# A change to a kernel

A Trainium2 kernel in raw Bass. Each change is traced through the code before it is run; then its result is given, and at the end why.

## The inputs

From the reference program:

~~~python
D_MODEL = 1024
BATCH = 1
SEQ = 1024
DEPTH = 2
GRID_W = 64
CTX_LEN = 256
N_MIXERS = 2
MIXER_MLA = 0
MIXER_CONV = 1
N_HEADS = 8
QK_NOPE = 128
QK_ROPE = 64
V_HEAD = 128
Q_LORA = 256
KV_LORA = 128
CONV_W = 3
D_FF = ((8 * D_MODEL + 3 * 256 - 1) // (3 * 256)) * 256
ROPE_THETA = 10000.0
NORM_EPS = 1e-6
Q_BLOCK = 128
ATTN_SCALE = 1.0 / math.sqrt(QK_NOPE + QK_ROPE)
N_MLA_LAYERS = (DEPTH + N_MIXERS - 1) // N_MIXERS
N_CONV_LAYERS = DEPTH // N_MIXERS
kernel_name = "hybrid_mla_shortconv_dit_block"
_drawn_inputs = setup_inputs
def setup_inputs(seed: int = 0) -> dict:
    key = jax.random.key(seed)
    ks = jax.random.split(key, 24)
    f32 = jnp.float32
    def nrm(k, shape, scale):
        return jax.random.normal(k, shape, f32) * scale
    def gain(k, shape):
        return 1.0 + 0.02 * jax.random.normal(k, shape, f32)
    d = D_MODEL
    return {
        "x": nrm(ks[0], (BATCH, SEQ, d), 1.0),
        "c": nrm(ks[1], (BATCH, d), 1.0),
        "ctx": nrm(ks[2], (BATCH, CTX_LEN, d), 1.0),
        "c_ctx": nrm(ks[3], (d,), 1.0),
        "ada_w": nrm(ks[4], (DEPTH, d, 6 * d), 0.5 * d ** -0.5),
        "ada_b": nrm(ks[5], (DEPTH, 6 * d), 0.02),
        "norm_mix": gain(ks[6], (DEPTH, d)),
        "norm_ffn": gain(ks[7], (DEPTH, d)),
        "mla_w_dq": nrm(ks[8], (N_MLA_LAYERS, d, Q_LORA), d ** -0.5),
        "mla_q_norm": gain(ks[9], (N_MLA_LAYERS, Q_LORA)),
        "mla_w_uq": nrm(ks[10], (N_MLA_LAYERS, Q_LORA, N_HEADS * (QK_NOPE + QK_ROPE)), Q_LORA ** -0.5),
        "mla_w_dkv": nrm(ks[11], (N_MLA_LAYERS, d, KV_LORA + QK_ROPE), d ** -0.5),
        "mla_kv_norm": gain(ks[12], (N_MLA_LAYERS, KV_LORA)),
        "mla_w_ukv": nrm(ks[13], (N_MLA_LAYERS, KV_LORA, N_HEADS * (QK_NOPE + V_HEAD)), KV_LORA ** -0.5),
        "mla_w_o": nrm(ks[14], (N_MLA_LAYERS, N_HEADS * V_HEAD, d), (N_HEADS * V_HEAD) ** -0.5),
        "conv_w_in": nrm(ks[15], (N_CONV_LAYERS, d, 3 * d), d ** -0.5),
        "conv_w": nrm(ks[16], (N_CONV_LAYERS, CONV_W, d), CONV_W ** -0.5),
        "conv_w_out": nrm(ks[17], (N_CONV_LAYERS, d, d), d ** -0.5),
        "ffn_w_gate": nrm(ks[18], (DEPTH, d, D_FF), d ** -0.5),
        "ffn_w_up": nrm(ks[19], (DEPTH, d, D_FF), d ** -0.5),
        "ffn_w_down": nrm(ks[20], (DEPTH, D_FF, d), D_FF ** -0.5),
        "final_norm": gain(ks[21], (d,)),
    }
def setup_inputs(seed=0):
    import zlib
    import numpy as np
    out = dict(_drawn_inputs(seed))
    spreads = {}
    factors = {'ctx': 6.91,
     'norm_mix': 4.946,
     'norm_ffn': 6.331,
     'mla_q_norm': 8.0,
     'mla_kv_norm': 8.0,
     'final_norm': 2.752}
    for name, (base, spread) in spreads.items():
        noise = np.random.default_rng([zlib.crc32(name.encode()), seed]).standard_normal(out[name].shape)
        drawn = base * np.exp(spread * noise) if base else spread * noise
        out[name] = __import__('jax').numpy.asarray(drawn.astype(out[name].dtype))
    for name, factor in factors.items():
        out[name] = (out[name] * factor).astype(out[name].dtype)
    return out
~~~

## The kernel

This version passes the check below. Parts that the changes do not touch are left out, as marked.

~~~python
from collections import defaultdict
from contextlib import ExitStack
import numpy as np
import concourse.bass as bass
from concourse import mybir
F32 = mybir.dt.float32
F32R = mybir.dt.float32r
ALU = mybir.AluOpType
ACT = mybir.ActivationFunctionType
AX_X = mybir.AxisListType.X
P = 128
D = 1024
T = 1024
TC = 256
TK = T + TC
KD = D // P
HT = 512
# ... lines 18 to 22 left out
FFN_BLOCKS = FF // (2 * P)
CONV_BLOCKS = D // (2 * P)
EPS = 1e-6
SCALE = float(1.0 / np.sqrt(NOPE + ROPE))
KT = TK // P
# ... lines 28 to 38 left out
class Counts:
    def __init__(self):
        self.n, self.i, self.per, self.start = defaultdict(int), None, {}, {}
    def add(self, name, k=1):
        self.n[name] += k
    def at(self, name, back=0):
        v = self.n[name] - back
        per = self.per.get(name, 0) if self.i is not None else 0
# ... lines 47 to 49 left out
    def leave(self, passes):
        for name, v in list(self.n.items()):
            rise = v - self.start.get(name, 0)
            assert rise == self.per.get(name, 0), (name, rise)
            self.n[name] = self.start.get(name, 0) + rise * passes
        self.i = None
RING_KINDS = ("T", "OH", "B", "W", "R", "Q")
SPLIT_KINDS = {"T", "W", "Q"}
QUERY_STAGE = (("W", 0), ("R", 0), ("R", 1), ("Q", 0), ("Q", 1))
FOLLOW_AT = {4: ("W", 0), 6: ("Q", 0), 8: ("Q", 1)}
NORM_AT = {4: 0, 8: 1, 12: 2}
MOD_AT = {5: 0, 7: 1}
MOD_LAST = {1: (2, 0), 3: (2, 1), 5: (3, 0), 7: (3, 1)}
PARTS_AT = {6: (0,), 7: (1,), 8: (2,), 9: (3,), 0: (4,), 1: (5, 6), 2: (7,), 3: (8,), 4: (9, 10), 5: (11,)}
EXP_AT = {9: 0, 2: 1, 4: 2, 6: 3}
EARLY_PARTS = 4
def group_script(gb, last):
    out = []
    def scores(k):
        group = gb + 2 if k >= 6 else gb + 1
        if last and group > 3:
            return
        for n in PARTS_AT[k]:
            out.append(("S", group, n))
            if n % 3 == 2:
                out.append(("M", group, n // 3))
    for k in range(KT):
        if k > 0:
            out.append(("PV", gb, k))
        group, at = (gb, k + 2) if k + 2 < KT else (gb + 1, k + 2 - KT)
        if not (last and group > 3):
            out.append(("T", group, at))
        if k in EXP_AT:
            group = gb + 2 if k == 9 else gb + 1
            if not (last and group > 3):
                out.append(("X", group, EXP_AT[k]))
        scores(k)
        if k == 0:
            out.append(("PV", gb, 0))
        if k == 1:
            out.append(("OH", gb, 0))
        if k == 4:
            out.append(("B", gb, 0))
        if k == 2:
            out.append(("V", gb, 0))
        if gb % 2 == 1 and not last:
            if k == 1:
                out.append(("HW", gb, 0))
            if pair_leads(gb) and 4 <= k <= 8:
                out.append((QUERY_STAGE[k - 4][0], gb, QUERY_STAGE[k - 4][1]))
            if not pair_leads(gb) and k in FOLLOW_AT:
                out.append((FOLLOW_AT[k][0], gb, FOLLOW_AT[k][1]))
        if gb % 2 == 0 and not (last and gb == 2):
            if k == 3:
                out.append(("UV", gb, 0))
            if k in (0, 4):
                out.append(("F", gb, k // 4))
    return out
def head_parity(gb):
    return 0 if gb % 4 in (1, 2) else 1
def pair_leads(gb):
    return head_parity(gb) == 0
PRE_ITEMS = [("HW", -3, 0), ("UV", -3, 0), ("W", -3, 0), ("R", -3, 0), ("Q", -3, 0)]
FIRST_ITEMS = ([item for n in range(9) for item in
                [("S", 0, n)] + ([("M", 0, n // 3)] if n % 3 == 2 else [])
                + ([("X", 0, n // 3 - 1)] if n % 3 == 0 and n else [])]
               + [("R", -3, 1), ("S", 0, 9), ("S", 0, 10), ("X", 0, 2), ("HW", -1, 0), ("Q", -3, 1), ("S", 0, 11),
                  ("W", -1, 0), ("F", -3, 1), ("M", 0, 3), ("X", 0, 3), ("Q", -1, 0),
                  ("Q", -1, 1)]
               + [("S", 1, 0), ("S", 1, 1), ("S", 1, 2), ("M", 1, 0), ("T", 0, 0), ("X", 1, 0), ("S", 1, 3),
                  ("T", 0, 1)])
# ... lines 121 to 123 left out
def ring_items(items):
    return [item for item in items if item[0] in RING_KINDS]
def value_parity(gb):
    return 1 if gb in (0, 3) else 0
J_XA, J_CTX, J_XB, J_QA, J_KVC, J_KVA, J_KVB, J_QB, J_MIX = range(9)
def job_cols(j):
    return TC if j in (J_CTX, J_KVC) else HT
def job_n(j):
    return {J_KVC: KVL, J_KVA: KVL, J_KVB: KVL, J_QA: QL, J_QB: QL}.get(j, D)
# ... lines 133 to 141 left out
GATES = [mod_col(0, GATE1), mod_col(0, GATE2), mod_col(1, GATE1), mod_col(1, GATE2)]
A, B = 0, 1
# ... lines 144 to 161 left out
        out.extend(((phase, blk, name, f), at, slot) for name, f, at, slot in tiles)
# ... lines 163 to 173 left out
WINO = FFN_BLOCKS - 1
# ... lines 175 to 192 left out
def at_first(s):
    return s % WINO == 0
def at_end(s):
    return s % WINO == WINO - 1
# ... lines 197 to 210 left out
def corner_gl(s, corner):
    return (GL_F0 if s < WINO else GL_F1) + 4 * (s % WINO + 1) + corner_at(s, corner)
def sum_n(s, mat, name):
    return 8 * s + 4 * mat + SUMS.index(name) + 1
def down_at(s):
    return (D_F0 if s < WINO else D_F1) + 2 * (s % WINO)
TILES = tile_stream()
TILE_N = {key: n for n, (key, _, _) in enumerate(TILES)}
# ... lines 219 to 227 left out
UNITS = ((A, 0), (A, 1), (B, 0), (B, 1))
PAIR_A = [(f, k) for k in range(KD - 2) for f in range(2)] + [(f, k) for f in range(2) for k in range(KD - 2, KD)]
PAIR_B = [(0, 0), (0, 1), (0, 2), (1, 0)] + [(f, k - 2 * f) for k in range(3, KD) for f in (1, 0)] + [(1, KD - 2), (1, KD - 1)]
CONV_E = (("c", A, 0), ("x", A, 0), ("b", A, 0), ("c", A, 1), ("x", A, 1), ("b", A, 1),
          ("c", B, 0), ("x", B, 0), ("c", B, 1), ("x", B, 1), ("b", B, 0), ("b", B, 1))
E_AT = {key: n for n, key in enumerate(CONV_E)}
CS_AT = {key: n for n, key in enumerate(key for key in CONV_E if key[0] != "x")}
ZM_AT = {key: n for n, key in enumerate(key for key in CONV_E if key[0] == "x")}
N_F0_MOD = 6 * KD
ROWS_OF = {s: range(6 * s - 6, 6 * s) for s in range(1, WINO - 1)}
CONV_FIRST = (("c", 0), ("x", 0), ("b", 0), ("c", 1), ("x", 1), ("b", 1))
CONV_SLOT = {("c", 0): 0, ("x", 0): 1, ("b", 0): 6, ("c", 1): 2, ("x", 1): 3, ("b", 1): 7}
PASSES = HEADS // 2 - 1
QT = HT // 2
QUARTER = (slice(HT, HT + QT), slice(HT + QT, T))
PART = (slice(0, QT), slice(QT, HT))
def last_bank(m):
    return 4 + m if m < 4 else m - 4
def last_n(q, m):
    return KD * q + m + 1
RING_FIRST = len(ring_items(PRE_ITEMS + FIRST_ITEMS))
RING_PASS = len(ring_items([item for gb in range(4) for item in group_script(gb, False)]))
RING_LAST = len(ring_items([item for gb in range(4) for item in group_script(gb, True)]))
LAST_QUERY = RING_FIRST + PASSES * RING_PASS - 1
RING_ALL = RING_FIRST + PASSES * RING_PASS + RING_LAST + 1
PREP = {(1, 1): ("wo", 0), (1, 3): ("wo", 1), (1, 4): ("o", 0, A), (1, 6): ("o", 1, A),
        (1, 8): ("o", 2, A), (1, 9): ("o", 3, A), (2, 1): ("wo", 2), (2, 6): ("wo", 3), (3, 3): ("o", 0, B), (3, 4): ("o", 1, B), (3, 5): ("o", 2, B), (3, 6): ("o", 3, B)}
PREP_LOW = {((2, 7) if what == ("wo", 3) else at): what for at, what in PREP.items()}
def build(nc, x_t, ctx_t, cc, c_row, ada_pe, ada_rows, vec, consts, rope, head_w, stream, out_t):
    ctx = ExitStack()
    base = (nc.sbuf_base + 31) // 32 * 32
    def sb(name, shape, dt, at):
        assert base + at + 4 * int(np.prod(shape)) <= nc.sbuf_usable_end, name
        return nc.alloc_sbuf_tensor_at(name, [P, *shape], dt, offset=base + at)
# ... lines 262 to 265 left out
    mods = sb("mods", [96], F32, 1024)
# ... lines 267 to 291 left out
    x0_hi = [sb(f"x0{half}_hi", [KD, HT], F32R, H0 + 16384 * n) for n, half in enumerate("ab")]
# ... lines 293 to 297 left out
    qn_hi, qn_lo = pair("qn", [QK, T], K0 + 20480)
    tab = sb("tab", [2, T], F32, K0 + 36864)
# ... lines 300 to 318 left out
    X0 = W1 + 8192
    ctx_sb, ctx_lo = sb("ctx_sb", [KD, TC], F32, X0), sb("ctx_lo", [KD, TC], F32R, X0)
    ctx_hi = sb("ctx_hi", [KD, TC], F32R, W1)
    kvf = sb("kvf", [TK], F32, X0)
    bias_row = sb("bias_row", [HT], F32, X0 + 9216)
    cond = sb("cond", [KD, COND], F32, X0 + 11264)
    one_col = sb("one_col", [COND], F32, X0 + 12288)
    sq4 = [sq[0], sq[1], rstd[1], rsb[1]]
    pbuf = sb("pbuf", [8, TK], F32, A0)
    tok_hi, tok_lo = pair("tok", [KT, P], A0 + 40960)
    olat_hi, olat_lo = pair("olat", [HT], A0 + 51200)
    qa = [pair(f"qa{p}", [T], A0 + 55296 + 12288 * p) for p in range(2)]
    qr = [sb(f"qr{p}", [T], F32R, A0 + 55296 + 12288 * p + 8192) for p in range(2)]
# ... lines 332 to 335 left out
    ones_r = sb("ones_r", [P], F32R, X0 + 11264)
    rinv_hi, rinv_lo = sb("rinv_hi", [4], F32R, X0 + 11776), sb("rinv_lo", [4], F32, X0 + 11808)
    inv_rows = sb("inv_rows", [HT], F32, Q0 + 10240)
    assert Q0 + 12288 <= W1
    olat = sb("olat", [HT], F32, X0 + 9216)
    hraw = sb("hraw", [HW + P], F32, W1)
    hw_hi, hw_lo = pair("hw", [HW], W1 + 3072)
    wa_hi, wa_lo = pair("wa", [QK, P], X0 + 5120)
    uv = [pair(f"uv{p}", [P], X0 + 7168 + 1024 * p) for p in range(2)]
    x = sb("x", [KD, T], F32, K0)
    h = sb("h_hi", [KD, T], F32R, B0), sb("h_lo", [KD, T], F32R, H0 + 2048)
# ... lines 347 to 349 left out
    g_hi, g_lo = pair("g", [2, T], G0)
    G1 = G0 + 16384
    ab = [sb(f"ab{k}", [HT], F32, G1 + 2048 * k) for k in range(2)]
    assert G1 + 4096 <= R0 + 8192, (G1, R0)
    row_f = sb("row_f", [D], F32, X0 + 8192)
    mod_raw_f = sb("mod_raw_f", [D], F32, G1)
    sq_a = [sb(f"sq_a{k}", [HT], F32, X0 + 8192 + 2048 * k) for k in range(2)]
    acc_a = sb("acc_a", [HT], F32, N0)
    bsb = [sb(f"bsb{f}", [HT], F32, X0 + 2048 * f) for f in range(2)]
    zb = [sb(f"zb{f}", [T + 2], F32, X0 + 4096 + 4128 * f) for f in range(2)]
    op_hi, op_lo = sb("op_hi", [4, HT], F32R, N0), sb("op_lo", [4, HT], F32R, N0 + 8192)
    op_full = sb("op_full", [4, HT], F32, N0 + 8192)
    w_hi_f, w_lo_f = sb("w_hi_f", [8, D], F32, K0 + 32768), sb("w_lo_f", [8, D], F32, K0 + 65536)
    g_full = [sb("g_full0", [2, T], F32, G0), sb("g_full1", [2, T], F32, G0 + 8192)]
    rq = sb("rq", [4, D], F32, W1)
    part_u = [sb("part_ug", [HT], F32, G1 + 4096), sb("part_uu", [HT], F32, H0)]
    o_hi = {(0, A): sb("o_hi0a", [4, HT], F32R, Q0), (0, B): sb("o_hi0b", [4, HT], F32R, X0),
            (1, A): sb("o_hi1a", [4, HT], F32R, B0), (1, B): sb("o_hi1b", [4, HT], F32R, A0 + 55296)}
    def slabs(t, at):
        return t[:, at:at + 2, :].rearrange("p s (q n) -> p (s q) n", n=HT)
    halves = (slice(0, HT), slice(HT, T))
    b_full = (slabs(w_hi_f, 6), slabs(w_lo_f, 6))
    operand_b = {"B11": (h[0][:, 0:KH, halves[A]], h[1][:, 0:KH, halves[A]]),
                 "B21": (h[0][:, KH:KD, halves[A]], h[1][:, KH:KD, halves[A]]),
# ... lines 374 to 386 left out
    ps = ctx.enter_context(nc.psum_tensor("ps", [P, 8, 512], F32))
    flat = ps[:].rearrange("p b n -> p (b n)")
    def sem(name):
        return ctx.enter_context(nc.semaphore("s_" + name))
    in_small, in_ctx, in_tab, in_row = (sem(n) for n in ("in_small", "in_ctx", "in_tab", "in_row"))
    in_x = [sem(f"in_x{k}") for k in range(KD)]
    in_xh = [[sem(f"in_x{half}{n}") for n in range(2)] for half in "ab"]
    in_ada = [sem(f"in_ada{k}") for k in range(8)]
    in_raw = [sem("in_raw0"), sem("in_raw1")]
    in_pw = [sem(f"in_pw{n}") for n in range(PRO_TILES)]
    x_top, sw_top, sw_low, shift_set, bias_mm, kv_t, q_t, q_first = (
        sem(n) for n in "x_top sw_top sw_low shift_set bias_mm kv_t q_t q_first".split())
    ada_row_a, ada_row_v, ada_sel, bias_row_set, bias_sel, bias_set, x_sq, sq_mm, sq_row = (
        sem(n) for n in "ada_row_a ada_row_v ada_sel bias_row_set bias_sel bias_set x_sq sq_mm sq_row".split())
    in_mod = [sem("in_mod0"), sem("in_mod1")]
    in_head, out_done = sem("in_head"), sem("out_done")
    in_modf = sem("in_modf")
    const_set, silu_done, ada_mm, mod_set, mod_p, mod_c, mod_out, mod_used, sv_set = (
        sem(n) for n in "const_set silu_done ada_mm mod_set mod_p mod_c mod_out mod_used sv_set".split())
    sqd, sqa, st_sum, st_sd, st_dg, st_bc, st_rs, n_lo = (
        sem(n) for n in "sqd sqa st_sum st_sd st_dg st_bc st_rs n_lo".split())
    t_hi, t_lo, pj, dn, xe = (sem(n) for n in ("t_hi", "t_lo", "pj", "dn", "xe"))
    kv_sq, q_sq, kr_t, kr_sh, kr_rot, kv_done, kr_done, q_done, tok_t, tok_h, tok_done = (
        sem(n) for n in "kv_sq q_sq kr_t kr_sh kr_rot kv_done kr_done q_done tok_t tok_h tok_done".split())
    hw_h, hw_l, uv_h, uv_l, rg, ra, rd, s_mm, mx, ex, ri, pv, ol_r, ol_l, q_sh, q_rot, q_ready = (
        sem(n) for n in "hw_h hw_l uv_h uv_l rg ra rd s_mm mx ex ri pv ol_r ol_l q_sh q_rot q_ready".split())
    o_h, sil, gm, cs, zm, gl, fin = (sem(n) for n in ("o_h", "sil", "gm", "cs", "zm", "gl", "fin"))
    v = sem("v")
    wait_end = sem("wait_end")
    in_q = [sem(f"in_q{n}") for n in range(4)]
    in_dn = [sem("in_dn0"), sem("in_dn1")]
    op_h, op_l, op_sum, prod = sem("op_h"), sem("op_l"), sem("op_sum"), sem("prod")
    b_sum, b_h, b_l, b_set = sem("b_sum"), sem("b_h"), sem("b_l"), sem("b_set")
    part_1, part_in, corner_act, corner_full, corner_top, dn_h, dn_l = (
        sem(n) for n in "part_1 part_in corner_act corner_full corner_top dn_h dn_l".split())
    in_cv, cv_h, cv_l = [sem(f"in_cv{n}") for n in range(6)], sem("cv_h"), sem("cv_l")
    warmed, sv_ctx, sel_set = sem("warmed"), sem("sv_ctx"), sem("sel_set")
    gp = sem("gp")
    modf_c = sem("modf_c")
    h_mul, h_top = sem("h_mul"), sem("h_top")
    sq_end, fin_a, fin_p = sem("sq_end"), sem("fin_a"), sem("fin_p")
    dn_q, xe_q = sem("dn_q"), sem("xe_q")
    sq_last = [tmp[0], tmp[1], ab[0], ab[1]]
    HALF = (slice(0, HT), slice(HT, T))
    ALL = slice(None)
    def acc_of(j):
        if j == J_XB:
            return rstd[0]
        if j in (J_MIX + 2, J_MIX + 6):
# ... lines 436 to 449 left out
    def k_cols(t, first, end, k):
        return t[:, first:end, k * P:(k + 1) * P]
# ... lines 452 to 461 left out
    def out_bank(d, m):
        return m % 4 if d < D_OUT + 2 else 4 + m % 4
# ... lines 464 to 475 left out
    def part_w(s, mat):
        return ab[mat][:] if at_end(s) else g_full[mat][:, CORNER_F["C21"], HALF[A]]
# ... lines 478 to 483 left out
    def _(sp):
# ... lines 485 to 576 left out
        sp.wait_ge(dn, 8 * (D_OUT + 1) + 8)
# ... lines 578 to 583 left out
        def down_in(s):
            at = f0_at if s < WINO else f1_at
            sp.wait_ge(dn, 8 * (down_at(s) + 2))
            for f in range(2):
                sp.dma_start(w_lo_f[:, 4 + f, :], stream[at(6 * (s % WINO + 1) + 4 + f)]).then_inc(in_dn[f], 16)
# ... lines 589 to 614 left out
        sp.wait_ge(dn, 8 * D_F0)
# ... lines 616 to 619 left out
        for free, names in (("S2", (("c", 0), ("x", 0))), ("S3", (("b", 0), ("b", 1))), ("A22", (("c", 1), ("x", 1)))):
            sp.wait_ge(prod, product_n(WINO - 1, UP, free) + 1)
# ... lines 622 to 625 left out
        sp.wait_ge(op_l, product_n(WINO - 1, GATE, "S4") + 1)
# ... lines 627 to 631 left out
        for m in range(KD):
            sp.wait_ge(fin, m + 1)
            sp.dma_start(out_t[m * P:(m + 1) * P, HALF[A]], x[:, m, HALF[A]]).then_inc(out_done, 16)
# ... lines 635 to 643 left out
    def _(pe):
# ... lines 645 to 807 left out
        def query_item(kind, k):
# ... lines 809 to 820 left out
            else:
                pe.wait_ge(rd, C.at("rd", C.n["rd"] - turned["W"]))
# ... lines 823 to 826 left out
        def out_part(d, m):
# ... lines 828 to 832 left out
            if place >= 4 and not (d == 2 and m < 4):
                pe.wait_ge(xe, place - 3)
# ... lines 835 to 843 left out
            last.then_inc(dn, 1)
# ... lines 845 to 849 left out
        def item(kind, gb, k, last_pass=False):
            if kind == "S":
                return scores_part(gb, k)
            if kind == "T":
                if k == 0:
                    pe.wait_ge(ex, C.at("ex", C.n["ex"] - tiles_done[gb]))
                bank = ring("T")
# ... lines 857 to 861 left out
            elif kind == "PV":
                if last_pass and gb == 3 and k >= 1 and k <= KD:
# ... lines 864 to 868 left out
                mm3(ps[:, 7, :], (tok_hi, tok_lo), (ALL, k, ALL), (pt_hi, pt_lo),
                    (ALL, (10 * gb + k) % 4, ALL), k == 0, k == KT - 1).then_inc(pv, 1)
            elif kind == "OH":
# ... lines 872 to 874 left out
            elif kind == "B":
# ... lines 876 to 882 left out
            elif kind in ("W", "R", "Q"):
                query_item(kind, k)
        def group(gb, last_pass):
            for kind, group_n, k in group_script(gb, last_pass):
                item(kind, group_n, k, last_pass)
        def enter_groups():
# ... lines 889 to 891 left out
            turned["W"] = 0
        turned["W"] = 0
        pe.wait_ge(bias_set, 1)
        item("W", -3, 0)
# ... lines 896 to 900 left out
        item("R", -3, 0)
        job_sum(J_KVB)
        item("Q", -3, 0)
# ... lines 904 to 910 left out
        for b in TOK_ORDER:
            for t in range(min(4, KT - 4 * b)):
# ... lines 913 to 917 left out
        for entry in FIRST_ITEMS:
            if entry == ("R", -3, 1):
# ... lines 920 to 935 left out
            for gb in range(4):
                group(gb, False)
            C.leave(PASSES)
        enter_groups()
        for gb in range(4):
            group(gb, True)
        def bank_free(d, m):
            if 8 * d + m >= 4:
                pe.wait_ge(xe, 8 * d + m - 3)
        def down(d, slots, g, cols):
            for m in range(KD):
                bank_free(d, m)
                for f, slot in enumerate(slots):
                    last = mm3(ps[:, 4 + m % 4, :], (w_hi, w_lo), (ALL, slot, slice(m * P, (m + 1) * P)),
                               g, (ALL, f, cols), f == 0, f == len(slots) - 1)
                last.then_inc(dn, 1)
        def down_late(d, g_at, sum_of, bcast_of):
            for f in range(2):
# ... lines 954 to 956 left out
                for m in range(4):
# ... lines 958 to 961 left out
                    if f == 1:
                        last.then_inc(dn, 1)
                        if sum_of is not None and m == 2:
                            job_bcast(bcast_of)
            for m in range(4, KD):
# ... lines 967 to 970 left out
                last.then_inc(dn, 1)
        def inner(phase, half, turn, order, job_at=()):
# ... lines 973 to 989 left out
        def one_product(s, mat, name, job=None):
            n = product_n(s, mat, name)
            pe.wait_ge(op_l, n + 1)
            if at_first(s) and name in ("S2", "S3", "S1", "A22"):
                pe.wait_ge(b_l, 4 * (s // WINO) + ("S2", "S3", "S1", "A22").index(name) + 1)
# ... lines 995 to 1001 left out
        def bank_read(s, mat, name):
# ... lines 1003 to 1009 left out
            elif at_first(s):
                phase = "f0" if s < WINO else "f1"
# ... lines 1012 to 1018 left out
        def down_of(d, half):
            for m in range(KD):
# ... lines 1021 to 1024 left out
                last.then_inc(dn, 1)
        def down_end(s, d, half, corners):
            for at, corner in enumerate(corners):
                f = CORNER_F[corner]
                pe.wait_ge(gl, corner_gl(s, corner))
                for m in range(4):
# ... lines 1031 to 1034 left out
                    if at == 1:
                        last.then_inc(dn, 1)
            for m in range(4, KD):
# ... lines 1038 to 1041 left out
                last.then_inc(dn, 1)
# ... lines 1043 to 1095 left out
        def wino_block(s, job_a):
            d_was = down_at(s)
            phase = "f0" if s < WINO else "f1"
            products(s, (GATE, "A11"), (GATE, "A12"))
            if at_first(s):
                tiles_ready(phase, 0, "down", 1)
                pe.wait_ge(gl, (GL_F0 if s < WINO else GL_F1) + 2)
# ... lines 1103 to 1127 left out
            if at_first(s):
                pe.wait_ge(gl, (GL_F0 if s < WINO else GL_F1) + 4)
# ... lines 1130 to 1138 left out
        def conv(turn, job_b, job_a):
            for blk in range(CONV_BLOCKS):
                first, end = blk == 0, blk == CONV_BLOCKS - 1
                for e, (name, half, f) in enumerate(CONV_E):
                    tiles_ready("conv", blk, name, f)
                    if e >= 4 or not first:
                        was, at = (blk, e - 4) if e >= 4 else (blk - 1, e + 8)
                        if CONV_E[at][0] == "x":
                            pe.wait_ge(zm, conv_zm(was, *CONV_E[at][1:]))
                        else:
                            pe.wait_ge(cs, conv_cs(was, *CONV_E[at]))
                    elif e == 0:
                        pe.wait_ge(part_in, read_n(WINO - 1, "C12", UP))
# ... lines 1152 to 1186 left out
    def _(act):
# ... lines 1188 to 1215 left out
        def squares_tops(j, of, first=0, end=KD):
# ... lines 1217 to 1279 left out
        def prepare(what, n, half=None):
# ... lines 1281 to 1298 left out
        def item(kind, gb, k, group_n=0):
            if kind == "X":
                exp_tile(gb, k)
            elif kind in RING_KINDS:
                ring_out(kind, k, gb, head_parity(gb), group_n)
            elif kind == "HW":
                head_hi(gb)
            elif kind == "UV":
                value_hi(head_parity(gb))
        def group(gb, last_pass, group_n):
            for kind, turn, k in group_script(gb, last_pass):
                item(kind, turn, k, group_n)
                if kind == "PV":
                    if last_pass and (gb, k) in PREP:
                        prepare(*PREP[gb, k])
        def mods_to_place(i):
            C.add("mod_p", 8)
            act.wait_ge(mod_p, C.at("mod_p"))
            copy(cols_of(mods, i * 8 + N_PE_MOD, 8), mod_new[:]).then_inc(mod_out, 1)
# ... lines 1318 to 1344 left out
        kv_squares(J_KVC, T, 1, 1)
# ... lines 1346 to 1348 left out
        item("W", -3, 0)
# ... lines 1350 to 1356 left out
        item("R", -3, 0)
        job_sqrt(J_KVB)
        item("Q", -3, 0)
# ... lines 1360 to 1364 left out
        for at, b in enumerate(TOK_ORDER):
            n = min(4, KT - 4 * b)
# ... lines 1367 to 1381 left out
                group(gb, False, i * 4 + gb)
            mods_to_place(i)
            C.leave(passes)
        for gb in range(4):
            group(gb, True, 4 * passes + gb)
        mods_to_place(passes)
        def squares_of(j, d, m):
            act.wait_ge(xe, 8 * d + m + 1)
            squares(j, m, x[:, m, HALF[j % 2]], HT)
        def h_top_of(turn, half, k):
            shift, _ = AFTER[turn]
            act.wait_ge(h_mul, KD * (2 * turn + half) + k + 1)
            nc.scalar.activation(h[0][:, k, HALF[half]], tmp[k % 2][:], ACT.Identity,
                                 bias=mods[:, shift + k:shift + k + 1], scale=1.0).then_inc(h_top, 1)
        def silu_of(phase, blk, unit):
# ... lines 1397 to 1400 left out
        def h_full_of(turn, k):
            shift, _ = AFTER[turn]
            act.wait_ge(h_mul, KD * (2 * turn + B) + k + 1)
            nc.scalar.activation(b_full[k // KH][:, k % KH, :], tmp[k % 2][:], ACT.Identity,
                                 bias=mods[:, shift + k:shift + k + 1], scale=1.0).then_inc(b_set, 1)
# ... lines 1406 to 1429 left out
            act.wait_ge(prod, product_n(s, mat, "A11") + 1)
            if s > 0:
                act.wait_ge(part_in, read_n(s - 1, "C12", mat))
            copy(part_u[mat][:], ps[:, product_bank(s, mat, "A11"), :]).then_inc(part_1, 1)
        def down_top(s, f):
            act.wait_ge(in_dn[f], 16 * (s + 1))
            copy(w_hi[:, 4 + f, :], w_lo_f[:, 4 + f, :]).then_inc(dn_h, 1)
        def wino_block(s, jobs_a):
            phase = "f0" if s < WINO else "f1"
            part_copy(s, GATE)
            if not at_first(s):
                corner_split(s - 1, "C12")
                operand_top(s, 2)
                operand_top(s, 3)
            operand_top(s, 4)
            operand_top(s, 5)
            if at_first(s):
                b_top(phase, "T1")
            corner_gate(s, "C11")
            part_copy(s, UP)
            operand_top(s, 6)
            operand_top(s, 7)
            corner_split(s, "C11")
# ... lines 1453 to 1470 left out
        def wino_end(s, jobs_a):
# ... lines 1472 to 1480 left out
            if s < WINO:
                for n in range(2):
                    conv_top(n)
            for m in range(KD):
                squares_of(jobs_a, down_at(s) + 2, m)
# ... lines 1486 to 1490 left out
        def conv_top(n):
            slot = CONV_SLOT[CONV_FIRST[n]]
            act.wait_ge(in_cv[n], 16)
            act.wait_ge(prod, product_n(WINO - 1, UP, "S2" if n < 2 else "S1") + 1)
            copy(w_hi[:, slot, :], w_lo_f[:, slot, :]).then_inc(cv_h, 1)
        def ffn_wino(phase, turn, d_before, jobs_b, jobs_a):
            s0 = 0 if phase == "f0" else WINO
            job_sqrt(jobs_b)
            for f in range(2):
                top(phase, 0, "down", f, (dn, 8 * d_before + 8))
# ... lines 1501 to 1515 left out
            for s in range(s0, s0 + WINO):
                wino_block(s, jobs_a)
        def conv_start(turn, jobs_b):
            d = down_at(WINO - 1) + 3
            for k in range(KD):
                h_top_of(turn, A, k)
# ... lines 1522 to 1529 left out
        def squares_last(q, first, end):
            for m in range(first, end):
# ... lines 1532 to 1566 left out
        def gate_out(blk, name, half, f):
            act.wait_ge(pj, conv_pj(blk, name, half, f))
            if name == "c":
                if half == B:
                    act.wait_ge(zm, conv_zm(blk, A, f))
# ... lines 1572 to 1583 left out
        def conv(turn, jobs_b, jobs_a):
            for blk in range(CONV_BLOCKS):
                first, end = blk == 0, blk == CONV_BLOCKS - 1
# ... lines 1587 to 1640 left out
        act.wait_ge(dn, 8 * (D_OUT + 1) + 8)
# ... lines 1642 to 1665 left out
    def _(dve):
# ... lines 1667 to 1767 left out
        def ring_lo(kind, k, gb, par):
# ... lines 1769 to 1774 left out
            if kind == "R":
                dve.sem_inc(wait_end, 1)
            if kind == "W":
                lo_part(wa_lo[:].rearrange("p k n -> p (k n)"), ps[:, bank, 0:QK * P],
                        wa_hi[:].rearrange("p k n -> p (k n)")).then_inc(rd, 1)
            elif kind == "R":
                nc.vector.stream_shuffle(qsh[k][:], qsb[k][:], MASK16).then_inc(q_sh, 1)
            elif kind == "T":
# ... lines 1783 to 1786 left out
        def rope_done(k, par, first):
# ... lines 1788 to 1795 left out
                last.then_inc(q_first, 1)
            elif k == 0:
                own(last)
            else:
                last.then_inc(q_ready, 1)
        def to_x(d, m, gate):
            half = d % 2
            dve.wait_ge(dn, 8 * d + m + 1)
            if d < 2:
                dve.wait_ge(in_x[m], 16)
            nc.vector.scalar_tensor_tensor(out=x[:, m, HALF[half]], in0=ps[:, out_bank(d, m), :],
                                           scalar=mods[:, gate + m:gate + m + 1], in1=x[:, m, HALF[half]],
                                           op0=ALU.mult, op1=ALU.add).then_inc(xe, 1)
        def low(phase, blk, name, f):
# ... lines 1810 to 1817 left out
        def prepare(what, n, half=None):
# ... lines 1819 to 1822 left out
        def mods_ready():
            first = slice(N_PE_MOD, N_PE_MOD + N_ATT_MOD - 8)
            dve.wait_ge(mod_out, HEADS // 2 - 1)
            own(nc.vector.tensor_tensor(mods[:, first], mods[:, first], adab[:, first], ALU.add))
            scale_vec(2, mods[:, mod_col(0, SCALE2):mod_col(0, SCALE2) + KD], 1).then_inc(sv_set, 1)
        def head_lo(gb):
            C.add("hw_h")
            dve.wait_ge(hw_h, C.at("hw_h"))
            used = slice(0, HW if pair_leads(gb) else 3 * P)
# ... lines 1832 to 1854 left out
        def value_latent():
            C.add("pv", KT)
# ... lines 1857 to 1860 left out
        def value_split():
            dve.wait_ge(ol_r, C.at("ol_r"))
            own(nc.vector.tensor_copy(olat_hi[:], olat[:]))
            lo_part(olat_lo[:], olat[:], olat_hi[:]).then_inc(ol_l, 1)
        def item(kind, gb, k):
            if kind == "M":
                row_max(k)
            elif kind == "V":
                row_inverse(gb)
            elif kind == "PV" and k == KT - 1:
                value_latent()
            elif kind in RING_KINDS:
                ring_lo(kind, k, gb, head_parity(gb))
                if kind == "T" and k == 1 and gb > 0:
                    value_split()
            elif kind == "HW":
                head_lo(gb)
            elif kind == "UV":
                value_lo(head_parity(gb))
            elif kind == "F":
                rope_done(k, head_parity(gb), gb == -3)
        def mod_row(gb, k):
# ... lines 1883 to 1890 left out
        def group(gb, last_pass):
            for kind, turn, k in group_script(gb, last_pass):
                if kind == "PV":
                    if last_pass and gb >= 2:
                        if gb == 3 and k in MOD_LAST:
                            mod_row(*MOD_LAST[k])
                    elif k in MOD_AT:
                        mod_row(gb, MOD_AT[k])
                    if last_pass and (gb, k) in PREP_LOW:
                        prepare(*PREP_LOW[gb, k])
                    if last_pass and gb == 3 and 2 <= k:
                        to_x(D_OUT, k - 2, GATES[0])
                    if last_pass and (gb, k) == (3, 1):
                        mods_ready()
                item(kind, turn, k)
                if last_pass and (kind, gb, k) == ("PV", 3, KT - 1):
                    value_split()
        lows("a", 0, KD)
        job_diag(J_XA)
        ada_row_out(0, 3)
        both = ada_picked(0)
        own(nc.vector.tensor_tensor(mods[:, KD:2 * KD], both[:, 0, :], adab[:, KD:2 * KD], ALU.add))
        scale_vec(1, mods[:, KD:2 * KD], 0).then_inc(sv_set, 1)
        own(nc.vector.tensor_tensor(ctx_mod[:, KD:2 * KD], both[:, 1, :], adab[:, KD:2 * KD], ALU.add))
# ... lines 1915 to 1931 left out
        by_rstd(kvf[:, T:TK], 2, J_CTX, 3).then_inc(kv_t, 1)
# ... lines 1933 to 1946 left out
        keys_out(0, T, TC)
        job_diag(J_QA)
        keys_in(1, 1, J_XA, 6, 0)
        item("W", -3, 0)
        job_diag(J_KVC)
        queries(J_QA, 0)
        by_rstd(kvf[:, HT:T], 2, J_XB, 7).then_inc(kv_t, 1)
        job_diag(J_KVA)
        latents(J_KVC, T, 1)
# ... lines 1956 to 1959 left out
        item("R", -3, 0)
# ... lines 1961 to 1964 left out
        item("Q", -3, 0)
# ... lines 1966 to 1973 left out
        for at, b in enumerate(TOK_ORDER):
            n = min(4, KT - 4 * b)
# ... lines 1976 to 1995 left out
        for gb in range(4):
# ... lines 1997 to 2063 left out
        def b_part(phase, name):
# ... lines 2065 to 2070 left out
            elif name == "T1":
                own(nc.vector.tensor_tensor(b12, b12, b11[0].bitcast(F32), ALU.subtract))
                nc.vector.tensor_tensor(b12, b12, b11[1].bitcast(F32), ALU.subtract).then_inc(b_sum, 1)
            elif name == "T2":
# ... lines 2075 to 2089 left out
        def part(s, what, mat):
            dve.wait_ge(prod, product_n(s, mat, READ_OF[what]) + 1)
            at = product_bank(s, mat, READ_OF[what])
            f, cols = CORNER_F.get(what), HALF[CORNER_HALF.get(what, 0)]
# ... lines 2094 to 2096 left out
            elif what == "C21" and not at_end(s):
                dve.wait_ge(part_in, read_n(s, "C22", mat))
            elif what != "U2":
# ... lines 2100 to 2102 left out
            elif what == "U3":
# ... lines 2104 to 2121 left out
        def row_f_at(s, n):
            for row in ROWS_OF.get(s, ())[n:n + 1]:
                mod_row_f(row)
        def wino_block(s, gate, job_a):
            phase = "f0" if s < WINO else "f1"
            d_was = down_at(s)
# ... lines 2128 to 2132 left out
            if at_first(s):
                b_part(phase, "T4")
                to_x(d_was, 0, gate)
                to_x(d_was, 1, gate)
                ffn_inner(phase, 0, 3)
                to_x(d_was, 2, gate)
                to_x(d_was, 3, gate)
# ... lines 2140 to 2144 left out
                dve.wait_ge(dn, 8 * d_was + KD)
                part(s, "C11", GATE)
                sums(s, UP)
                part(s, "C11", UP)
                operand_low(s, 6)
                corner_mult(s, "C11")
                part(s, "U2", GATE)
                operand_low(s, 7)
            else:
                for m in range(4):
                    to_x(d_was, m, gate)
                row_f_at(s, 0)
            for m in range(4, KD):
                to_x(d_was, m, gate)
            if not at_first(s):
                part(s, "C11", GATE)
                sums(s, UP)
                part(s, "C11", UP)
                corner_mult(s, "C11")
                operand_low(s, 6)
                part(s, "U2", GATE)
                operand_low(s, 7)
            corner_low(s, "C11")
            row_f_at(s, 1)
# ... lines 2169 to 2171 left out
            if s == WINO - 1:
# ... lines 2173 to 2180 left out
            row_f_at(s, 2)
            part(s, "U3", UP)
            operand_low(s, 11)
            row_f_at(s, 3)
# ... lines 2185 to 2187 left out
            for m in range(4):
                to_x(d_was + 1, m, gate)
            operand_low(s, 12)
            row_f_at(s, 4)
            if at_first(s):
                b_low(phase, "T4")
            for m in range(4, KD):
                to_x(d_was + 1, m, gate)
# ... lines 2196 to 2209 left out
            row_f_at(s, 5)
# ... lines 2211 to 2213 left out
        def wino_end(s, gate, job_a):
            d_was = down_at(s)
            for m in range(4):
                to_x(d_was + 1, m, gate)
            operand_low(s, 9)
            for m in range(4, KD):
                to_x(d_was + 1, m, gate)
# ... lines 2221 to 2234 left out
            for m in range(KD):
                to_x(d_was + 2, m, gate)
                if s < WINO and m in (1, 3):
# ... lines 2238 to 2248 left out
        def ffn_wino(phase, turn, gate, job_b, job_a):
# ... lines 2250 to 2264 left out
            for s in range(s0, s0 + WINO):
                wino_block(s, gate, job_a)
                if s == WINO - 2:
                    dve.wait_ge(modf_c, N_F0_MOD)
                    own(nc.vector.tensor_tensor(mods[:, 48:96], mods[:, 48:96], adab[:, 48:96], ALU.add))
                    scale_vec(3, mods[:, mod_col(1, SCALE1):mod_col(1, SCALE1) + KD], 2).then_inc(sv_set, 1)
                    scale_vec(4, mods[:, mod_col(1, SCALE2):mod_col(1, SCALE2) + KD], 3).then_inc(sv_set, 1)
# ... lines 2272 to 2350 left out
        def conv(turn, gate, job_b, job_a):
            for f in range(2):
                own(nc.vector.memset(zb[f][:], 0.0))
            for blk in range(CONV_BLOCKS):
                first, end = blk == 0, blk == CONV_BLOCKS - 1
# ... lines 2356 to 2403 left out
                for m in range(4):
                    to_x(d_b, m, gate)
                for k in range(4):
                    h_chunks(turn + 1, A, k, k + 1)
                    to_x(d_b, k + 4, gate)
                h_chunks(turn + 1, A, 4, KD)
        rest = slice(N_PE_MOD + N_ATT_MOD - 8, N_PE_MOD + N_ATT_MOD)
        dve.wait_ge(mod_out, passes + 1)
        own(nc.vector.tensor_tensor(mods[:, rest], mods[:, rest], adab[:, rest], ALU.add))
        for n in range(4, 8):
            split_head(n, A)
            if n % 2:
                to_x(D_OUT + 1, n // 2 - 2, GATES[0])
        dve.wait_ge(rg, RING_ALL)
        for n in range(4, 6):
            low("out", 0, "wo", n)
            to_x(D_OUT + 1, n - 2, GATES[0])
        for m in range(4, 6):
            to_x(D_OUT + 1, m, GATES[0])
        low("out", 0, "wo", 6)
        to_x(D_OUT + 1, 6, GATES[0])
        low("out", 0, "wo", 7)
        to_x(D_OUT + 1, 7, GATES[0])
        for n in range(4, 8):
            split_head(n, B)
        for m in range(3):
            to_x(D_OUT + 2, m, GATES[0])
# ... lines 2431 to 2433 left out
        for m in range(3, KD):
            to_x(D_OUT + 2, m, GATES[0])
        for m in range(2):
            to_x(D_OUT + 3, m, GATES[0])
        job_diag(J_MIX)
        to_x(D_OUT + 3, 2, GATES[0])
        to_x(D_OUT + 3, 3, GATES[0])
        dve.wait_ge(sv_set, 1)
        for k in range(4):
            h_chunks(0, A, k, k + 1)
            to_x(D_OUT + 3, k + 4, GATES[0])
        h_chunks(0, A, 4, KD)
        ffn_wino("f0", 0, GATES[1], J_MIX + 1, J_MIX + 2)
        conv_start(1, GATES[1])
        conv(1, GATES[2], J_MIX + 3, J_MIX + 4)
        ffn_wino("f1", 2, GATES[3], J_MIX + 5, J_MIX + 6)
        final()
    @block.gpsimd
    def _(pool):
# ... lines 2453 to 2473 left out
        def group(gb, last_pass):
            for kind, _, k in group_script(gb, last_pass):
                if kind == "R":
                    rotate_queries(k)
        rotate_queries(0)
        for kind, _, k in FIRST_ITEMS:
            if kind == "R":
# ... lines 2481 to 2487 left out
        for gb in range(4):
            group(gb, True)
        def squares_sum(j):
            for m in range(1, KD):
                add_squares(j, m, HT)
        squares_sum(J_MIX)
        squares_sum(J_MIX + 1)
        for j in range(J_MIX + 2, J_MIX + 7):
            squares_sum(j)
        def add_last(q, m):
            C.add("sqd", 2 if m == 1 else 1)
            pool.wait_ge(sqd, C.at("sqd"))
            C.add("sqa")
            total = acc[(J_MIX + 7) % 2][:, PART[q]]
            nc.gpsimd.tensor_tensor(total, total, sq[C.n["sqa"] % 2][:, PART[q]], ALU.add).then_inc(sqa, 1)
            pool.wait_ge(sqa, C.at("sqa"))
# ... lines 2504 to 2512 left out
def kernel(x, c, ctx, c_ctx, ada_w, ada_b, norm_mix, norm_ffn, mla_w_dq, mla_q_norm, mla_w_uq, mla_w_dkv,
# ... lines 2514 to 2522 left out
    def per_feature(a):
        return np.asarray(a).reshape(-1, P).T
# ... lines 2525 to 2538 left out
        gate, up, down = cols(ffn_w_gate[layer]), cols(ffn_w_up[layer]), rows(ffn_w_down[layer])
# ... lines 2540 to 2556 left out
    token = np.arange(T)
# ... lines 2558 to 2563 left out
    arrays = {
        "x_t": np.asarray(x)[0].T, "ctx_t": np.asarray(ctx)[0].T, "cc": cc, "c_row": np.asarray(c)[0],
        "ada_pe": cols(ada_w[0][:, :2 * D]), "ada_rows": np.concatenate([rows(ada_w[0][:, 2 * D:].T), rows(ada_w[1].T)]),
# ... lines 2567 to 2569 left out
    arrays = {name: np.ascontiguousarray(a) for name, a in arrays.items()}
    aps = [nc.dram_tensor(name, a.shape, F32, kind="ExternalInput").ap() for name, a in arrays.items()]
    out_t = nc.dram_tensor("out_t", (D, T), F32, kind="ExternalOutput").ap()
    build(nc, *aps, out_t)
    result = run_bass_kernel_spmd(nc, [arrays], core_ids=[0]).results[0]["out_t"]
    return np.ascontiguousarray(result.T)[None]
~~~

## The check

Each version is built for the chip and then run in the instruction-level simulator with its race detector on. The run must end, and the outputs must be finite and agree with the reference within bounds. A version can fail by a data race, a semaphore race, a deadlock, NaN or inf, wrong values, a read of memory that it has not written, or a refusal by the build. The simulator fills memory that was never written with NaN and refuses most reads of bytes that still belong to an earlier tile.

## Change 1, to the kernel above

~~~diff
--- before.py
+++ after.py
@@ -241,6 +241,9 @@
 QT = HT // 2
 QUARTER = (slice(HT, HT + QT), slice(HT + QT, T))
 PART = (slice(0, QT), slice(QT, HT))
+FAR = {down_at(s): n for n, s in enumerate(range(WINO + 1, 2 * WINO - 1))}
+def xe_at(d, m):
+    return 8 * (d - sum(was < d for was in FAR)) + m + 1
 def last_bank(m):
     return 4 + m if m < 4 else m - 4
 def last_n(q, m):
@@ -357,6 +360,8 @@
     acc_a = sb("acc_a", [HT], F32, N0)
     bsb = [sb(f"bsb{f}", [HT], F32, X0 + 2048 * f) for f in range(2)]
     zb = [sb(f"zb{f}", [T + 2], F32, X0 + 4096 + 4128 * f) for f in range(2)]
+    far = [*(sb(f"far{k}", [HT], F32, X0 + 8192 + 2048 * k) for k in range(2)),
+           *(sb(f"far{k}", [HT], F32, G1 + 2048 * (k - 2)) for k in range(2, 4))]
     op_hi, op_lo = sb("op_hi", [4, HT], F32R, N0), sb("op_lo", [4, HT], F32R, N0 + 8192)
     op_full = sb("op_full", [4, HT], F32, N0 + 8192)
     w_hi_f, w_lo_f = sb("w_hi_f", [8, D], F32, K0 + 32768), sb("w_lo_f", [8, D], F32, K0 + 65536)
@@ -426,6 +431,7 @@
     h_mul, h_top = sem("h_mul"), sem("h_top")
     sq_end, fin_a, fin_p = sem("sq_end"), sem("fin_a"), sem("fin_p")
     dn_q, xe_q = sem("dn_q"), sem("xe_q")
+    far_set, far_in = sem("far_set"), sem("far_in")
     sq_last = [tmp[0], tmp[1], ab[0], ab[1]]
     HALF = (slice(0, HT), slice(HT, T))
     ALL = slice(None)
@@ -940,8 +946,11 @@
         for gb in range(4):
             group(gb, True)
         def bank_free(d, m):
-            if 8 * d + m >= 4:
-                pe.wait_ge(xe, 8 * d + m - 3)
+            was, at = (d, m - 4) if m >= 4 else (d - 1, m + 4)
+            if was in FAR:
+                pe.wait_ge(far_set, KD * FAR[was] + at + 1)
+            elif was >= 0:
+                pe.wait_ge(xe, xe_at(was, at))
         def down(d, slots, g, cols):
             for m in range(KD):
                 bank_free(d, m)
@@ -1386,7 +1395,7 @@
             group(gb, True, 4 * passes + gb)
         mods_to_place(passes)
         def squares_of(j, d, m):
-            act.wait_ge(xe, 8 * d + m + 1)
+            act.wait_ge(xe, xe_at(d, m))
             squares(j, m, x[:, m, HALF[j % 2]], HT)
         def h_top_of(turn, half, k):
             shift, _ = AFTER[turn]
@@ -1434,15 +1443,30 @@
         def down_top(s, f):
             act.wait_ge(in_dn[f], 16 * (s + 1))
             copy(w_hi[:, 4 + f, :], w_lo_f[:, 4 + f, :]).then_inc(dn_h, 1)
+        def far_out(d, first, end):
+            for m in range(first, end):
+                n = KD * FAR[d] + m
+                act.wait_ge(dn, 8 * d + m + 1)
+                if n >= 4:
+                    act.wait_ge(far_in, 16 * (n - 3))
+                nc.scalar.mul(far[n % 4][:], ps[:, out_bank(d, m), :],
+                              mods[:, GATES[3] + m:GATES[3] + m + 1]).then_inc(far_set, 1)
         def wino_block(s, jobs_a):
             phase = "f0" if s < WINO else "f1"
+            d_was = down_at(s)
             part_copy(s, GATE)
             if not at_first(s):
                 corner_split(s - 1, "C12")
                 operand_top(s, 2)
                 operand_top(s, 3)
+            if d_was in FAR:
+                far_out(d_was, 0, 4)
             operand_top(s, 4)
+            if d_was in FAR:
+                far_out(d_was, 4, 6)
             operand_top(s, 5)
+            if d_was in FAR:
+                far_out(d_was, 6, KD)
             if at_first(s):
                 b_top(phase, "T1")
             corner_gate(s, "C11")
@@ -1800,6 +1824,8 @@
                 last.then_inc(q_ready, 1)
         def to_x(d, m, gate):
             half = d % 2
+            if d == down_at(2 * WINO - 1) and m == 0:
+                dve.wait_ge(far_in, 16 * KD * len(FAR))
             dve.wait_ge(dn, 8 * d + m + 1)
             if d < 2:
                 dve.wait_ge(in_x[m], 16)
@@ -2151,11 +2177,13 @@
                 part(s, "U2", GATE)
                 operand_low(s, 7)
             else:
-                for m in range(4):
+                if d_was not in FAR:
+                    for m in range(4):
+                        to_x(d_was, m, gate)
+                row_f_at(s, 0)
+            if d_was not in FAR:
+                for m in range(4, KD):
                     to_x(d_was, m, gate)
-                row_f_at(s, 0)
-            for m in range(4, KD):
-                to_x(d_was, m, gate)
             if not at_first(s):
                 part(s, "C11", GATE)
                 sums(s, UP)
@@ -2492,8 +2520,17 @@
                 add_squares(j, m, HT)
         squares_sum(J_MIX)
         squares_sum(J_MIX + 1)
-        for j in range(J_MIX + 2, J_MIX + 7):
+        for j in range(J_MIX + 2, J_MIX + 6):
             squares_sum(j)
+        pool.wait_ge(xe, xe_at(down_at(WINO), KD - 1))
+        for d, first in FAR.items():
+            for m in range(KD):
+                n = KD * first + m
+                pool.wait_ge(far_set, n + 1)
+                if n >= KD:
+                    pool.wait_ge(far_in, 16 * (n - KD + 1))
+                nc.gpsimd.dma_start(x[:, m, HALF[A]], far[n % 4][:], accum_op=ALU.add).then_inc(far_in, 16)
+        squares_sum(J_MIX + 6)
         def add_last(q, m):
             C.add("sqd", 2 if m == 1 else 1)
             pool.wait_ge(sqd, C.at("sqd"))
~~~

### Trace

1. The hunks in order.
   - `FAR` and `xe_at` are new tables over down indices.
   - `far0..3` are new F32 buffers `[128, 512]` at X0+8192, X0+10240, G1 and G1+2048.
   - `far_set` and `far_in` are new semaphores.
   - `bank_free` now waits on `far_set` or a renumbered `xe`.
   - `squares_of` takes the renumbered `xe`.
   - `far_out` on ScalarE reads banks 4 to 7 and writes `far[n % 4]`. It is called three times in `wino_block`.
   - `to_x` gains a wait on `far_in`.
   - VectorE's `wino_block` drops `to_x(d_was, ...)` for FAR.
   - GpSimd issues accumulating DMAs from `far` into `x`, placed between the square sums.

2. Constants. `D_FF` = ((8192 + 767) // 768) * 256 = 11 * 256 = 2816, so `FFN_BLOCKS` is 11 and `WINO` is 10. `FAR` runs over s = 11..18. With `down_at(s)` = D_F1 + 2 * (s % 10), its keys are D_F1+2, +4, ..., +16, numbered 0..7. That gives 8 * 8 = 64 tiles, n = 0..63. `far_in` ends at 16 * 64 = 1024, which is the `16 * KD * len(FAR)` in `to_x`. D_F1 itself is in an unseen line. The old `to_x` chose its half by `d % 2`, and the new DMA fixes `HALF[A]`. The stream alternates `d_was` and `d_was + 1` as halves A and B, so this agrees if D_F1 is even.

3. Does the renumbering of `xe` hold? For a non-FAR d, `xe_at(d, m)` subtracts 8 for each skipped d below it, and VectorE skips exactly those eight `to_x` increments.
   - `bank_free` at m = 0, d = D_F1+3 takes `was` = D_F1+2, at = 4: `far_set` 8 * 0 + 5. The old wait was on the same tile, 8d - 3.
   - At d = D_F1+2, m = 0, `was` = D_F1+1, not FAR: `xe_at(D_F1+1, 4)`, with nothing subtracted.
   - At d = D_F1+18, m = 4, `was` = d, at = 0: 8 * (d - 8) + 1.
   - For d = 0, m < 4, `was` = -1 and there is no wait, as before.

   The counts match. Other waits on `xe`, such as `pe.wait_ge(xe, place - 3)`, concern d below 4.

4. Is the ScalarE operand legal? It reads an fp32 PSUM bank, takes a `[128,1]` fp32 scale from `mods`, and writes SBUF. The Trainium skill's ScalarE page allows a per-partition pointer scale. Bank `out_bank(d, m)` is 4 + m % 4 here. `act.wait_ge(dn, 8 * d + m + 1)` puts the read after the matmul, and `far_set` puts the bank's next write after the read. `GATES[3]` belongs to the columns 48..95 that VectorE finished in the first feed-forward phase, and the later `dn` chain depends on it. Closed.

5. Who else owns the `far` bytes? X0+8192..12287 is also `sq_a`, `row_f` and part of `zb[1]`. `zb` is used in the convolution, finished before block 11. `rq` ends at W1+16384 = X0+8192, so it stops exactly at far0. `sq_a` may be written for J_MIX+6 in `wino_end`, after `xe_at(down_at(19) + 2, m)`. That `xe` comes after the `to_x` that waits for `far_in` 1024. G1..G1+4095 is `ab[0]` and `ab[1]`. `part_w` uses them only when `at_end(s)`, s = 19, and the U3 part in block 19, which writes them, follows the `to_x` with that wait. Unseen lines may hold other uses of `ab` and are not guessed at.

6. Is the accumulating DMA ordered with VectorE's updates of `x[:, m, HALF[A]]`? The first is issued after `pool.wait_ge(xe, xe_at(down_at(WINO), KD - 1))`, the last half-A update of s = 10. The next half-A update is `to_x(D_F1+18, 0)`, after all 1024 counts. Half-B updates touch other columns. Accumulate is a GpSimd feature, so the issuing queue is legal. These ends close.

7. Now the inner waits on `far_in`. Each DMA does `.then_inc(far_in, 16)` on the one semaphore. For n = 0..7 GpSimd waits only `far_set >= n + 1`. Trip by trip:
   - ScalarE writes far0..far3 with no `far_in` wait and counts `far_set` 1..4.
   - GpSimd issues DMAs 0, 1, 2 and 3 as those counts arrive, with no wait for any completion. All four may be in flight.
   - At n = 4 ScalarE does `act.wait_ge(far_in, 16 * (n - 3))`, that is 16, then overwrites far0, which DMA 0 reads.

   Question: does 16 mean DMA 0 is complete? The semaphore receives 16 single increments from each DMA, one per engine. Six from DMA 0, five from DMA 1 and five from DMA 2 also make 16. The skill's DMA page says exactly this: with two DMAs in flight on one semaphore, a wait for a multiple of 16 can pass before the earlier one has landed, and completion is not FIFO. No line makes GpSimd wait for DMA 0 before it issues DMA 1. The suspicion stands.

8. Could the issue order rescue it? All 64 DMAs leave the GpSimd queue, but the same page says nothing orders DMAs across the 16 engines, and a later one on the same engine may overlap an earlier one's write. Issue order does not order completion, so the wait can be met by different increments.

9. The second inner wait: at n = 8, `pool.wait_ge(far_in, 16 * (n - KD + 1))` waits for 16, so that DMA 0 into `x[:, 0, HALF[A]]` has landed before DMA 8 adds into the same bytes. ScalarE's waits for n = 5..8 need 32..80, so at least 80 counts are already in. But up to eight DMAs have issued, at most 128 counts. A missing share of DMA 0 is not excluded by the count alone: seven other DMAs supply up to 112. The accumulate reads and later writes its destination, and the skill warns that an overlapping write is lost. A middle trip, n = 32, waits 16 * 25 = 400 with up to 32 issued, 512 counts. The last, n = 63, waits 16 * 56 = 896 with 63 issued. Neither count identifies its DMA.

10. Contrast with the final wait: 1024 is the full total of all 64, so every increment is needed and it is unambiguous. The passing code keeps one semaphore per staging slot (`in_dn[0]`, `in_dn[1]`), where `far_in` is shared by four slots.

11. Deadlock? GpSimd reaches the loop after J_MIX+5, whose squares precede block 11. ScalarE's `far_out(d, 0, 4)` waits on `dn` of m = 0..3, placed before `operand_top(s, 4)`. Whether PE runs those downs before needing that operand lies in unseen lines. Nothing printed shows a cycle.

12. Weighing. The arithmetic, buffers and bank order close where printed. The fault met first is ScalarE's wait for `far_in >= 16` at n = 4, in block 11, with up to four DMAs outstanding on that semaphore. The waits of step 9 have the same defect. A resulting data race on `far` or `x`, or wrong values, would be its consequence. The forecast is a semaphore race on `far_in`, with some chance that the checker treats one queue's increments as ordered.

Verdict before the run: it fails with a semaphore race (chance of passing: 17 in 100).

### Result

The version failed with a semaphore race.

~~~text
SemaphoreRace: Activation (I-15089) waits for semaphore $253 s_far_in >= 16, which can be met by Pool (I-21140) (incremented it to 16) and also by Pool (I-21146) (incremented it to 64): on hardware the wait may pass after either.
~~~

## Trying a fix

Step 7 found this fault: Activation I-15089 is `far_out`'s wait at n = 4 for `s_far_in >= 16`. Pool I-21140 is DMA 0, reaching 16, and I-21146 is DMA 3, reaching 64. Each DMA must be ordered after its predecessor's completion. Pool's issue loop supplies that without further semaphores beyond $253 and also mends step 9's wait.

~~~diff
--- before.py
+++ after.py
@@ -2528,6 +2528,6 @@
                 n = KD * first + m
                 pool.wait_ge(far_set, n + 1)
-                if n >= KD:
-                    pool.wait_ge(far_in, 16 * (n - KD + 1))
+                if n > 0:
+                    pool.wait_ge(far_in, 16 * n)
                 nc.gpsimd.dma_start(x[:, m, HALF[A]], far[n % 4][:], accum_op=ALU.add).then_inc(far_in, 16)
         squares_sum(J_MIX + 6)
~~~

DMA n is issued only after all 16 * n earlier counts, so every increment beyond `16 * (n - 3)` follows those that ScalarE counts, and additions to one row of `x` are ordered too. No cycle appears: DMA n needs only `far_set` n + 1 and DMA n - 1, while ScalarE needs DMA n - 4. The final 1024 and the semaphore total stay. The remaining risk is another user of the `far` bytes in left-out lines, hidden by the first message. Chance of passing: 77 in 100.

The patched version failed with a data race.

~~~text
RaceCondition: Single-core race (core 0)
WRITE(g_full0_177) without proper synchronization with prior op READ(g_hi_155) which is PE instruction #8222, but this WRITE is only synchronized with PE instructions through #8213.
Prior Instruction I-9889 :  PE Matmult out=[dt.float32@ps_set+3584:[[4096, 128], [1, 512]]] in=[dt.float32r@g_hi_155_set:[[2048, 128], [1, 512]], dt.float32r@w_lo_153_set+4992:[[8192, 128], [1, 128]]] start_tensor_calc=False stop_tensor_calc=False tile_size=(128, 128) tile_position=(0, 0) 
Current Instruction I-19727 : DVE TensorTensor wait:S[s_part_1]>=23 out=[dt.float32@g_full0_177_set:[[2048, 128], [1, 512]]] in=[dt.float32@part_ug_180_set:[[512, 128], [1, 512]], dt.float32@ps_set:[[4096, 128], [1, 512]]] op=AluOpType.add  update:S[s_part_in]++1
~~~

### A second try, on top of the first

The semaphore message is gone; the first try mended that fault, which hid a race. Each block adds two to `s_part_1`, so I-19727, waiting for 23, is `part(11, "C11", GATE)` writing the first half of `g_full0`. PE I-9889, instruction #8222, reads these bytes as `g_hi`. Its weight offset 4992 is 4 * 1024 + 896 and its PSUM offset 3584 is bank 7: likely the m = 7 down product of `d_was`. Before the change, `to_x(d_was, 7, gate)` waited for `dn` 8 * d_was + 8 just before that part. `if d_was not in FAR` removed the wait with the addition, leaving VectorE ordered only through #8213. VectorE must wait for that count before C11 replaces the corner, as the printed `at_first` branch does. The same line serves all eight FAR blocks and both matrices.

~~~diff
--- before.py
+++ after.py
@@ -2185,4 +2185,6 @@
                 for m in range(4, KD):
                     to_x(d_was, m, gate)
+            else:
+                dve.wait_ge(dn, 8 * d_was + KD)
             if not at_first(s):
                 part(s, "C11", GATE)
~~~

The count 8 * d_was + 8 is PE's last down product of `d_was`, so both `C11` writes follow every read of the old corner. The wait stands where VectorE waited before the change. PE now needs ScalarE's `far_set` to get there, and `far_out` shares its queue with `operand_top`; their needs from VectorE likely come earlier. The remaining risk is another order that the dropped `xe` counts gave to left-out lines, or another user of `far`. Chance of passing: 75 in 100.

The patched version passed the check.

The pass confirms both cures together; the patched version was not run on a chip. The first try's "Each DMA must be ordered after its predecessor's completion" is too strict: Pool's wait for `16 * n` adds more order than needed, since one semaphore per slot would do, and gives up the overlap between the DMAs. The second try's "the first half of `g_full0`" is false: the write covers 512 of its 2048 elements, a quarter. Its reading of the `C11` part and of the m = 7 product rests partly on left-out lines.

## Why change 1 failed

The rule for the first fault is on the Trainium skill's DMA page: a DMA's engines increment its semaphore independently, so with two DMAs in flight on one semaphore a wait for a multiple of 16 can pass on the later one's early increments. No such DMA needed guarding before the change: VectorE added these tiles to `x` itself.

The second fault has another rule: a write over bytes that another engine reads must be ordered after that engine's last read of them, directly or through other waits. `to_x` supplied it with `dve.wait_ge(dn, 8 * d + m + 1)`.

A chip could be harmed by the first fault: `far[0]` may be overwritten while DMA 0 still reads it (not run).

The trace in hindsight. Step 7 decided the first fault. No step found the second. Step 1 notes that VectorE drops `to_x(d_was, ...)` for FAR, and step 3 follows the lost `xe` increments, but nothing asks what the lost `dn` waits had protected. Step 12's statement that the arithmetic, buffers and bank order close therefore left out the corner buffers `g_full`.

Step 5 is slightly wrong: "only when `at_end(s)`, s = 19". With `WINO` = 10, `at_end` holds for s = 9 too; only 19 lies within the life of `far`. Its list of owners is also incomplete: `mod_raw_f` shares G1..G1+4095, and the last 8 bytes of `zb[0]` lie in `far0`; `ROWS_OF` and the convolution place their printed uses before block 11. Step 9 leaves out that ScalarE's own wait at n = 32 is for 464, stronger than Pool's 400.

Step 9's Pool waits were not reported; the patched version replaces them with the wait for all earlier DMAs. Steps 2, 3, 4, 5 and 11 lean on left-out lines (`D_F1`, other `xe` waits, `mod_col`, other `ab` uses, PE order). The patched version's pass speaks against a cycle or a clash there, but does not show those lines.

To carry over. When a change stages data through several slots by DMA, check that no wait for part of the total on one shared completion semaphore can be met by increments of a later DMA already in flight. The DMA page's rule is one semaphore per in-flight slot. When work moves to another engine, also ask which later writes of the old engine relied on the waits that leave with it.
